# Forward pass through hybrid attention, pooling, sparse attention and mixture-of-experts layers

A Trainium2 kernel in Tile, and a series of changes to it. Each change is traced through the code, then its result is given.

The kernel runs 256 tokens of width 1024 through hybrid layers, a pooling layer with a feed-forward layer, sparse attention, and a mixture of eight experts. Weights come from HBM in pieces of up to `[128, 2048]` through `wload`, into `raw` tiles or into extra tiles that `K.spare` hands out by the load count, and `W` splits each of its pieces into a high and a low part for TensorE. In the expert layer `run_experts` is a generator: five heavy experts run step by step, `hook` prepares later experts, and the three light experts advance between steps from rows gathered into box tiles. ScalarE and VectorE evacuate the PSUM banks. Tracked accesses order the engines, and a tile whose tag has no free slot waits until the tile holding one has been released.

## The inputs

The reference program's inputs, by name, type and shape:

~~~text
x: float32 [1, 256, 1024]
norm1_g: float32 [2, 1024]
w_in: float32 [2, 1024, 3600]
conv_w: float32 [2, 5, 1024]
gate_i_b: float32 [2, 8]
gate_f_b: float32 [2, 8]
head_norm_g: float32 [2, 512]
w_out: float32 [2, 1024, 1024]
norm2_g: float32 [2, 1024]
w_up: float32 [2, 1024, 4096]
w_down: float32 [2, 4096, 1024]
final_g: float32 [1024]
ln_g_2: float32 [2, 2, 1024]
ln_b_2: float32 [2, 2, 1024]
pool_w_2: float32 [1, 4, 256, 256]
pool_scale_2: float32 [1, 1024]
nsa_w_in_2: float32 [1, 1024, 2608]
nsa_pe_k_2: float32 [1, 32, 64]
nsa_w1_k_2: float32 [1, 2048, 128]
nsa_w2_k_2: float32 [1, 128, 64]
nsa_pe_v_2: float32 [1, 32, 64]
nsa_w1_v_2: float32 [1, 2048, 128]
nsa_w2_v_2: float32 [1, 128, 64]
nsa_w_out_2: float32 [1, 1024, 1024]
ffn_w_gu_2: float32 [1, 1024, 5632]
ffn_w_down_2: float32 [1, 2816, 1024]
moe_router_2: float32 [1, 1024, 8]
moe_w_gu_2: float32 [1, 8, 1024, 7168]
moe_w_down_2: float32 [1, 8, 3584, 1024]
~~~

## The kernel

This version passes the check below. Parts that the changes do not touch are left out, as marked.

~~~python
import math
from contextlib import ExitStack
import numpy as np
import concourse.bass as bass
import concourse.tile as tile
from concourse import mybir
from concourse.bass import ds
F32 = mybir.dt.float32
F32R = mybir.dt.float32r
BF16 = mybir.dt.bfloat16
I32 = mybir.dt.int32
AF = mybir.ActivationFunctionType
OP = mybir.AluOpType
AX = mybir.AxisListType
T, D = 256, 1024
KT = D // 128
ALPHA = 4.0 ** 0.25
NEG = -1.0e30
BIG = 3.0e38
POOL_W = (2, 4, 8, 16)
FE = 3584
FF2 = 2816
NE = 8
# ... lines 24 to 41 left out
def _consts():
# ... lines 43 to 63 left out
    A = np.zeros((4, T, T))
# ... lines 65 to 72 left out
    ccos, csin = np.tile(ccos, (1, 4)), np.tile(csin, (1, 4))
# ... lines 74 to 87 left out
    c4 = _pack([("su", su[:128, :128]), ("iota", np.tile(i[:128], (128, 1))),
                ("tri", np.tile(tri.reshape(1, 64), (128, 1))),
                ("first", np.tile([1000.0] + [0.0] * 7, (128, 1))),
                ("lim", np.array([[128.0, 192, 128, 256, 256, 64, 32, 256]])),
                ("i8", np.tile(np.arange(8), (128, 1))),
                ("i8p", np.tile(np.repeat(np.arange(8), 8), (128, 1)))])
# ... lines 94 to 97 left out
def wide(pool, n, size, dt=F32, **kw):
    return pool.tile([128, size // 4], dt, **kw)[:, :n]
def bc(ap, n):
    return ap[..., None].to_broadcast(list(ap.shape) + [n])
def wload(K, src, kt, n, cut=1):
    raw = K.spare.pop(K.loads)() if K.loads in K.spare else K.raw.tile([128, 2048], F32, name="raw", tag="raw")
# ... lines 104 to 111 left out
def wsplit(K, v, kt, n, perm=None, cut=1):
    nc = K.nc
    hi = K.hl.tile([128, 2048], F32R, name="whi", tag="whi")[:, :kt * n].rearrange("p (k n) -> p k n", k=kt)
    lo = K.hl.tile([128, 2048], F32R, name="wlo", tag="wlo")[:, :kt * n].rearrange("p (k n) -> p k n", k=kt)
# ... lines 116 to 129 left out
class Raw:
    def __init__(self, K, src, kt, n):
        self.per = min(kt, 2048 // n)
        self.parts = [wload(K, src[:, k:k + self.per, :], self.per, n) for k in range(0, kt, self.per)]
    def __call__(self, k, c0, c1):
        return self.parts[k // self.per][:, k % self.per, c0:c1]
class W:
    def __init__(self, K, src, kt, n, perm=None, per=None, cut=1):
# ... lines 138 to 140 left out
        for k0 in range(0, kt, per):
            q = min(per, kt - k0)
            self.parts.append(wsplit(K, wload(K, src[:, k0:k0 + q, :], q, n, cut), q, n, perm, cut))
    def __call__(self, k, c0, c1):
        hi, lo = self.parts[k // self.per]
        return hi[:, k % self.per, c0:c1], lo[:, k % self.per, c0:c1]
class Packed:
    def __init__(self, ap, per, k0=0, k1=None, n=slice(None)):
        self.ap, self.per, self.k0, self.n = ap, per, k0, n
    def __getitem__(self, at):
# ... lines 151 to 157 left out
def rows_kt(src):
    return src.rearrange("(k p) n -> p k n", p=128)
# ... lines 160 to 163 left out
def bank(K, tag):
    return K.ps.tile([128, 512], F32, name=tag, tag=tag, bufs=K.banks[tag])
def any_bank(K):
    K.flip = not K.flip
    return bank(K, "mm" if K.flip else "mx")
def evac_hl(K, dst_hi, dst_lo, ps):
    return (K.nc.scalar.activation(dst_hi, ps, AF.Copy),
            K.nc.vector.tensor_tensor(dst_lo, ps, dst_hi.bitcast(F32), op=OP.subtract))
def transpose_hl(K, xT, src, t, nk, k0=0):
    for q in range(0, nk, 4):
        n = min(4, nk - q)
# ... lines 175 to 180 left out
def inv_sqrt(K, out, in_):
    n = in_.shape[1]
    return K.nc.gpsimd.tensor_tensor(out, in_, K.mhalf[:in_.shape[0], 0:1].to_broadcast([in_.shape[0], n]), op=OP.pow)
def row_bc(K, pool, src, n, name=None, tag=None, tile=None):
    t = pool.tile([128, n], F32, name=name, tag=tag or name) if tile is None else tile
# ... lines 186 to 188 left out
def rms_factor(K, x, fill=None):
    nc = K.nc
    ss = K.xp.tile([128, 4], F32, name="ss", tag="ss", bufs=2)
    junk = K.xp.tile([128, 512], BF16, name="junk", tag="junk")
# ... lines 193 to 205 left out
def layer_norm(K, pool, x, g, b, out, fill=None, done=None, hold=()):
    nc = K.nc
    st = pool.tile([128, 16], F32, name="lnst", tag="lnst", bufs=2)
    mv = pool.tile([128, 4], F32, name="lnmv", tag="lnmv", bufs=2)
# ... lines 210 to 224 left out
    return last
def out_rows(K, wo, yT, k0, nk, x, scale=None, ws=None, tiles=(0, 1)):
    ws = ws or [W(K, wo[:, q:q + 2, :], 2, 1024) for q in range(k0, k0 + nk, 2)]
    for t in tiles:
# ... lines 229 to 237 left out
class Halves:
    def __init__(self, pool, name):
        self.h = [pool.tile([128, KT // 2, 2, T], F32R, name=f"{name}{q}", tag=f"{name}{q}") for q in range(2)]
# ... lines 241 to 246 left out
def new_xT(pool, name="xT"):
    return Halves(pool, name)
def tok(xT, k, t):
    return xT[:, k, 0, t * 128:(t + 1) * 128], xT[:, k, 1, t * 128:(t + 1) * 128]
def chan(xT, k):
    return xT[:, k, 0, :], xT[:, k, 1, :]
def gemm_cm(K, ps, w, c0, m, xT, nk=KT):
    for k in range(nk):
        mm3(K.nc, ps, w(k, c0, c0 + m), chan(xT, k), k == 0, k == nk - 1)
def gemm_tm(K, ps, w, c0, n, xT, t, nk=KT, k0=0, first=True, last=True):
    for k in range(nk):
        mm3(K.nc, ps, tok(xT, k0 + k, t), w(k, c0, c0 + n), first and k == 0, last and k == nk - 1)
def residual(K, x, acc, t, scale):
    def fill(h):
        o = x[:, t, h * 512:(h + 1) * 512]
        K.nc.vector.scalar_tensor_tensor(o, o, scale, acc[t][h], op0=OP.mult, op1=OP.add)
    return fill
def acc_banks(K):
    return [[bank(K, "acc") for _ in range(2)] for _ in range(2)]
def down_chunk(K, acc, w, hT, nk, first, last, tiles=(0, 1)):
    for t in tiles:
        for h in range(2):
            gemm_tm(K, acc[t][h], w, h * 512, 512, hT, t, nk=nk, first=first, last=last)
def rope_cm(K, pool, ps, cos, sin, perm, out, name="rp", scale=1.0, tag="mm"):
    nc = K.nc
    n = ps.shape[1]
    if tag is None:
        sw = pool.tile([128, n], F32, name=name + "r", tag=name + "r", bufs=2)
# ... lines 275 to 280 left out
    raw = pool.tile([128, n], F32, name=name + "r", tag=name + "r", bufs=2)
    nc.scalar.activation(raw, ps, AF.Copy, scale=scale)
    sw = bank(K, tag)[:, :n]
    nc.tensor.matmul(sw, perm, raw, start=True, stop=True)
    tmp = pool.tile([128, n], F32, name=name + "t", tag=name + "t", bufs=1)
    nc.vector.tensor_tensor(tmp, sw, sin, op=OP.mult)
    nc.vector.tensor_tensor(out, raw, cos, op=OP.mult)
    nc.vector.tensor_tensor(out, out, tmp, op=OP.add)
def small(K, c0, size, n):
    c = K.small_at[c0] = (K.small_at.get(c0, 0) + n) % size
    return K.small[:, c0 + c:c0 + c + n]
def softmax_rows(K, pool, s, mask, out, lsum):
    nc = K.nc
    mn = small(K, 0, 8, 1)
    nc.vector.tensor_tensor_reduce(out, s, mask, 1.0, BIG, op0=OP.add, op1=OP.min, accum_out=mn)
    nc.scalar.activation(out, out, AF.Exp, bias=mn, scale=-1.0, accum_out=lsum)
def dilated_half(K, pool, cst, qT, kT, v, yT, hq):
    nc = K.nc
    yA = pool.tile([128, 2, 256], F32, name="yA", tag="hm", bufs=2)
    lsum = pool.tile([128, 2, 4], F32, name="lsum", bufs=2)
    lc = cst("lc")
    po = bank(K, "mx").rearrange("p (t h d) -> p t h d", t=2, h=4)
    for hh in range(4):
        h = hq * 4 + hh
        pb = 64 * (h % 2)
        ps = bank(K, "acc")
        pt = ps.rearrange("p (j i) -> p j i", j=2)
        pT = pool.tile([128, 2, 256], F32, name="pT", bufs=2)
        sm = pool.tile([128, 2, 256], F32, name="sm", bufs=2)
        for t in range(2):
            s = ps[:, t * 256:(t + 1) * 256]
            nc.tensor.matmul(s, qT[pb:pb + 64, h // 2, t * 128:(t + 1) * 128], kT[pb:pb + 64, h // 2, :],
                             start=True, stop=True)
            softmax_rows(K, pool, s, lc[:, t * 256:(t + 1) * 256], sm[:, t, :], lsum[:, t, hh:hh + 1])
        for t in range(2):
            for j in range(2):
                nc.tensor.transpose(pt[:, j, t * 128:(t + 1) * 128], sm[:, t, j * 128:(j + 1) * 128], K.ident)
        if hh % 2:
            nc.vector.tensor_copy(pT, pt)
        else:
            nc.scalar.activation(pT, pt, AF.Copy)
        for t in range(2):
            for j in range(2):
                nc.tensor.matmul(po[:, t, hh, :], pT[:, j, t * 128:(t + 1) * 128],
                                 v[:, j, h * 64:(h + 1) * 64], start=j == 0, stop=j == 1)
    nc.vector.reciprocal(lsum, lsum)
    for t in range(2):
        nc.vector.tensor_tensor(yA[:, t, :].rearrange("p (h d) -> p h d", h=4), po[:, t], bc(lsum[:, t, :], 64),
                                op=OP.mult)
    rows_T(K, yT, [yA[:, t, :] for t in range(2)], 2, 4 + 2 * hq)
def rows_T(K, yT, src, nk, k0, tiles=(0, 1)):
    ps = bank(K, "mx")[:, :nk * 256].rearrange("p (k i) -> p k i", k=nk)
    for k in range(nk):
        for t in tiles:
            K.nc.tensor.transpose(ps[:, k, t * 128:(t + 1) * 128], src[t][:, k * 128:(k + 1) * 128], K.ident)
    c = slice(tiles[0] * 128, (tiles[-1] + 1) * 128)
    evac_hl(K, yT[:, k0:k0 + nk, 0, c], yT[:, k0:k0 + nk, 1, c], ps[:, :, c])
def conv_silu(K, pool, ps, taps, out):
    nc = K.nc
    y = pool.tile([128, 256], F32, name="cy", tag="rpr", bufs=2)
# ... lines 341 to 347 left out
    e = pool.tile([128, 256], F32, name="ce", bufs=2)
    nc.scalar.activation(e, y, AF.Tanh)
    nc.vector.scalar_tensor_tensor(out, e, 1.0, y, op0=OP.add, op1=OP.mult)
def gate_rows(K, pool, cst, gT, S):
# ... lines 352 to 355 left out
    ga = pool.tile([128, 4, 256], F32, name="ga", tag="qa")
    gb = pool.tile([128, 4, 256], F32, name="gb", tag="qb")
    gm = pool.tile([36, 256], F32, name="gm")
# ... lines 359 to 361 left out
    R = lambda q: gm if q == M else (ga if q < 4 else gb)[:36, q % 4, :]
# ... lines 363 to 388 left out
    col = pool.tile([128, 2, 2, 36], F32, name="gcol", bufs=1)
    nc.vector.tensor_copy(col, pt)
    S.col, S.M = col, R(M)
def mlstm_head(K, pool, cst, qT, kT, v1, gs, S, yT, h):
# ... lines 393 to 402 left out
    w = pool.tile([128, 6, 128], F32, name="mw", tag="mw", bufs=2)
# ... lines 404 to 416 left out
    hm = pool.tile([128, 2, 2, 128], F32, name="hm", tag="hm", bufs=2)
    ss = pool.tile([128, 3, 2], F32, name="mss", bufs=2)
    for t in range(2):
        po = bank(K, "acc")[:, :258].rearrange("p (d c) -> p d c", d=2)
        for d in range(2):
            if t == d:
                nc.tensor.matmul(po[:, d, :], wd[:, d, t], v1[:, t, h, :], start=True, stop=True)
            else:
                nc.tensor.matmul(po[:, d, :], wo[:, d], v1[:, d, h, :], start=True, stop=False)
                nc.tensor.matmul(po[:, d, :], wd[:, d, t], v1[:, t, h, :], start=False, stop=True)
        dn = small(K, 8, 8, 2)
        en = S.col[:, 1, t, :].rearrange("p (d c) -> p d c", c=4)[:, 0:9:8, h]
        nc.vector.scalar_tensor_tensor(dn, po[:, :, 128], -1.0, en, op0=OP.mult, op1=OP.max)
        nc.vector.tensor_tensor(dn, po[:, :, 128], dn, op=OP.max)
        nc.vector.reciprocal(dn, dn)
        o = hm[:, 0, t, :]
        nc.scalar.activation(o, po[:, 0, 0:128], AF.Copy, scale=dn[:, 0:1])
        nc.vector.scalar_tensor_tensor(o, po[:, 1, 0:128], dn[:, 1:2], o, op0=OP.mult, op1=OP.add)
        nc.scalar.activation(hm[:, 1, t, :], o, AF.Square, accum_out=ss[:, 0, t:t + 1])
    nc.vector.tensor_scalar(ss[:, 1, :], ss[:, 0, :], 4.0 / 128, 4e-6, op0=OP.mult, op1=OP.add)
# ... lines 437 to 442 left out
def first_weights(K, A, L):
    return W(K, rows_kt(A["w_in"][L])[:, :, 1024:1536], KT, 512, per=2 if L == 0 else None)
def hybrid_layer(K, x, L, A, cst, prm, n2g, gbias, rs, wv, late, pool2, ahead):
    nc = K.nc
    w_in = rows_kt(A["w_in"][L])
    with ExitStack() as es:
        pool = es.enter_context(K.tc.tile_pool(name=f"hy{L}", reuse_waits="tile", bufs=1))
        xn = pool.tile([128, 2, D], F32, name="xn", tag="xn")
        yT = new_xT(pool, name="yT")
        v1 = pool.tile([128, 2, 4, 129], F32, name="v1")
# ... lines 453 to 473 left out
        gT = pool.tile([16, 256], F32, name="gT")
        nc.scalar.activation(gT, ps, AF.Identity, bias=gbias[:, L:L + 1])
        S = Ctx()
        gate_rows(K, pool, cst, gT, S)
        K.hold = []
        gs = pool.tile([128, 2, 512], F32, name="gs", tag="gs")
        hg = row_bc(K, pool, A["head_norm_g"][L], 512, "hg")
        def gate_out(t, ps):
            nc.scalar.activation(gs[:, t, :], ps, AF.Tanh, scale=0.5)
            nc.vector.scalar_tensor_tensor(gs[:, t, :], gs[:, t, :], 1.0, hg, op0=OP.add, op1=OP.mult)
        mqk = pool.tile([128, 2, 4, 256], F32, name="mqk", tag="xn")
# ... lines 485 to 492 left out
        def head(h):
            mlstm_head(K, pool, cst, mqk[0], mqk[1], v1, gs, S, yT, h)
        wo = rows_kt(A["w_out"][L])
        av = pool.tile([128, 2, 512], F32, name="av")
        qk = [pool.tile([128, 4, 256], F32, name=nm, tag=tg) for nm, tg in (("aqT", "qa"), ("akT", "qb"))]
        def attn_qk(n, hq):
            c = (2064, 2576)[n] + hq * 256
            w = W(K, w_in[:, :, c:c + 256], KT, 256)
            for b in range(2):
                ps = bank(K, "mm")[:, :256]
                gemm_cm(K, ps, w, b * 128, 128, xT)
                rope_cm(K, pool, ps, cst("cos"), cst("sin"), cst("perm"), qk[n][:, hq * 2 + b, :],
                        scale=-0.125 if n == 0 else 1.0, tag=None if n else "mm")
        def attend(hq):
            dilated_half(K, pool, cst, qk[0], qk[1], av, yT, hq)
        mlstm_qk(0)
# ... lines 509 to 522 left out
    junk = pool.tile([128, D], F32, name="sq")
    relu = lambda: pool.tile([128, 512], F32, name="relu", bufs=2)
# ... lines 525 to 545 left out
    NF = 8
    def up(f):
        w = w0 if f == 0 else W(K, wu[:, :, f * 512:(f + 1) * 512], KT, 512)
        K.hold = K.hold if f == 0 else []
        hT = pool.tile([128, 4, 2, T], F32R, name="hT", bufs=2)
# ... lines 551 to 560 left out
    def down(f, hT, *t):
        w = W(K, wd[:, f * 4:f * 4 + 4, :], 4, 1024)
        return lambda *t: down_chunk(K, acc, w, hT, 4, f == 0, f == NF - 1, t)
# ... lines 564 to 577 left out
def pool_ahead(K, A, pool):
    nc = K.nc
    P = Ctx()
# ... lines 581 to 587 left out
    pc = pool.tile([128, C2.shape[1]], F32, name="poolc")
# ... lines 589 to 593 left out
def pool_mix(K, x, rs, P, pool):
# ... lines 595 to 597 left out
    x0 = pool.tile([128, 2, D], F32, name="x0")
# ... lines 599 to 615 left out
        def fill(h):
            o = x0[:, t, h * 512:(h + 1) * 512]
            nc.vector.scalar_tensor_tensor(o, o, ALPHA, pg[h], op0=OP.mult, op1=OP.add)
# ... lines 619 to 621 left out
def ffn_layer(K, x, A, hold):
    nc = K.nc
    with ExitStack() as es:
        pool = es.enter_context(K.tc.tile_pool(name="ffn", reuse_waits="tile", bufs=1))
# ... lines 626 to 640 left out
        NF = FF2 // 256
        def first():
            hT = pool.tile([128, 2, 2, T], F32R, name="hT", bufs=3)
            sg = pool.tile([128, 512], F32, name="sg", bufs=2)
# ... lines 645 to 652 left out
        def up(f):
            w1 = W(K, wg[:, :, f * 256:(f + 1) * 256], KT, 256)
            w2 = W(K, wg[:, :, FF2 + f * 256:FF2 + (f + 1) * 256], KT, 256)
            hT = pool.tile([128, 2, 2, T], F32R, name="hT", bufs=3)
# ... lines 657 to 660 left out
            sg = pool.tile([128, 512], F32, name="sg", bufs=2)
# ... lines 662 to 667 left out
        def down(f, hT):
            w = W(K, wd[:, f * 2:f * 2 + 2, :], 2, 1024)
            return lambda *t: down_chunk(K, acc, w, hT, 2, f == 0, f == NF - 1, t)
# ... lines 671 to 685 left out
def causal_group(K, pool, diag, q, k, v, po, tiles):
    nc = K.nc
    ls = pool.tile([128, 2, 4], F32, name="nls", bufs=4)
    c0, c1 = 128 * tiles[0], 384 if tiles[-1] else 128
    for i in range(4):
        ps = pt = bank(K, "acc")
        sm = pool.tile([128, 384], F32, name="nsm", bufs=3)
        pT = pool.tile([128, 384], F32, name="npT", bufs=2)
# ... lines 694 to 710 left out
def gated(K, pool, yg, po, r, first, tiles=(0, 1)):
# ... lines 712 to 716 left out
    tmp = pool.tile([128, 2, 4, 64], F32, name="ntmp", bufs=2)[:, s]
    K.nc.vector.tensor_tensor(tmp, po, bc(r, 64), op=OP.mult)
    K.nc.vector.tensor_tensor(yg, yg, tmp, op=OP.add)
def compressed_pair(K, pool, cst, qT, gp, kcb, vcb, gcol, yg, first):
# ... lines 721 to 726 left out
    sc = pool.tile([128, 2, 8, 32], F32, name="sc", bufs=1)
    cv = cst("cv").rearrange("p (t n) -> p t n", t=2)[:, :, None, :].to_broadcast([128, 2, 8, 32])
    nc.vector.tensor_tensor(sc, ps.rearrange("p t a i n -> p t (a i) n"), cv, op=OP.add)
    mx = pool.tile([128, 3, 2, 8], F32, name="cmx", bufs=2)
# ... lines 731 to 738 left out
    pcT = pool.tile([128, 512], F32, name="pcT", tag="kcr", bufs=1)
# ... lines 740 to 751 left out
def nsa_layer(K, x, A, route):
    nc = K.nc
    with ExitStack() as es:
        pool = es.enter_context(K.tc.tile_pool(name="nsa", reuse_waits="tile", bufs=1))
        qT = pool.tile([128, 2, 4, 256], F32, name="qT")
        yg = [pool.tile([128, 2, 4, 64], F32, name=f"yg{g}") for g in range(4)]
        lg, lb = (pool.tile([128, D], F32, name=n) for n in ("lng", "lnb"))
        vv = [pool.tile([128, 2, 4, 64], F32, name=f"vv{n}") for n in range(2)]
        ct = pool.tile([128, C3.shape[1]], F32, name="c3")
        cst = lambda n: ct[:O3[n][1], O3[n][0]:O3[n][0] + O3[n][2]]
        small = wide(pool, 160, 640 + 128, name="small")
        yTs = [pool.tile([128, 2, 2, T], F32R, name=f"yT{n}") for n in range(2)]
# ... lines 764 to 777 left out
        kT = [pool.tile([128, 2, 256], F32, name=f"kT{n}") for n in range(2)]
        gc = pool.tile([128, 2, 48], F32, name="gc")
        gcol = gc.rearrange("p t (h b) -> p t h b", b=3)
        kcb = pool.tile([128, 2, 2, 32], F32, name="kcb")
        vcb = pool.tile([128, 4, 4, 64], F32, name="vcb")
# ... lines 783 to 787 left out
        def gates():
# ... lines 789 to 791 left out
            gt = pool.tile([128, 2, 256], F32, name="gt", tag="kcr", bufs=1)[:48, 0, :]
# ... lines 793 to 805 left out
        def hidden(n):
# ... lines 807 to 810 left out
            rb = pool.tile([128, 2, 256], F32, name="kcr", tag="kcr", bufs=1)
# ... lines 812 to 815 left out
            blk = pool.tile([128, 16, 4, 15], F32, name="blk", bufs=1)
# ... lines 817 to 831 left out
            h = pool.tile([128, 60], F32, name=f"hid{n}")
            e = pool.tile([128, 60], F32, name="hide", bufs=2)
            hr = pool.tile([128, 60], F32, name="hidr", bufs=2)
# ... lines 835 to 838 left out
        def compressed():
            nc.gpsimd.memset(kcb, 0.0)
            nc.gpsimd.memset(vcb, 0.0)
            w2d = pool.tile([128, 2, 64], F32, name="w2d")
# ... lines 843 to 846 left out
            kc = pool.tile([128, 60], F32, name="kc")
# ... lines 848 to 899 left out
        S = Route(K, A) if route else None
# ... lines 901 to 906 left out
    def __init__(self, tile):
        self.tile, self.at = tile, 0
# ... lines 909 to 916 left out
class Route:
    def __init__(self, K, A):
        nc = K.nc
        self.K, self.off, n = K, {}, C4.shape[1]
        self.sc = sc = Scratch(K.xTp.tile([128, KT * T], F32, name="route", tag="xT0"))
        self.xT = K.xTp.tile([128, KT, T], F32, name="rxT", tag="xT1")
# ... lines 923 to 926 left out
        onsu = K.xp.tile([128, 256], F32R, name="onsu", tag="junk")
# ... lines 928 to 932 left out
        self.msk = K.xp.tile([128, 2, 8], F32R, name="msk", tag="msk")
# ... lines 934 to 961 left out
    def place(self, t):
        K, nc, Q, m = self.K, self.K.nc, self.Q, self.msk
        pr = bank(K, "acc")[:, :8]
        if t:
            nc.tensor.matmul(pr, self.on, m[:, 0, :], start=True, stop=False)
        ranked = nc.tensor.matmul(pr, self.su, m[:, t, :], start=t == 0, stop=True)
        nc.vector.tensor_tensor(Q[:, 2 + t, :], pr, self.off[t], op=OP.add)
        if t:
            pl = bank(K, "acc")[:, :8]
            for q in range(2):
                nc.tensor.matmul(pl, self.on, m[:, q, :], start=q == 0, stop=q == 1)
            nc.vector.tensor_copy(Q[:, 1, :], pl)
        return ranked
def route_order(K, pool, S):
    nc = K.nc
    sc, Q, lg, cst = S.sc, S.Q, S.lg, S.cst
    f = sc(2, 2, 8)
    for r in range(2):
        nc.vector.tensor_scalar(f[:, r], S.rk, float(r), None, op0=OP.is_equal)
    top = sc(2, 2, 8)
    sm = sc(6, 2)
    for r in range(2):
        nc.vector.tensor_tensor(top[:, r], f[:, r], lg, op=OP.mult)
        nc.vector.tensor_reduce(sm[:, r, :], top[:, r], axis=AX.X, op=OP.add)
    nc.vector.tensor_tensor(sm[:, 2, :], sm[:, 1, :], sm[:, 0, :], op=OP.subtract)
    nc.scalar.activation(sm[:, 2, :], sm[:, 2, :], AF.Exp)
    nc.vector.tensor_scalar(sm[:, 3, :], sm[:, 2, :], 1.0, None, op0=OP.add)
    nc.vector.reciprocal(sm[:, 3, :], sm[:, 3, :])
    nc.vector.tensor_tensor(sm[:, 4, :], sm[:, 2, :], sm[:, 3, :], op=OP.mult)
    nc.vector.tensor_tensor(Q[:, 4:6, :], f[:, 0], bc(sm[:, 3, :], 8), op=OP.mult)
    nc.vector.tensor_tensor(top[:, 0], f[:, 1], bc(sm[:, 4, :], 8), op=OP.mult)
    nc.vector.tensor_tensor(Q[:, 4:6, :], Q[:, 4:6, :], top[:, 0], op=OP.add)
    cnt = sc(8)
    nc.vector.tensor_tensor(cnt, Q[:, 1, :], cst("first"), op=OP.add)
    ca = cnt[:, :, None].to_broadcast([128, 8, 8])
    cb = cnt[:, None, :].to_broadcast([128, 8, 8])
    gt, ge = sc(8, 8), sc(8, 8)
    nc.vector.tensor_tensor(gt, cb, ca, op=OP.is_gt)
    nc.vector.tensor_tensor(ge, cb, ca, op=OP.is_equal)
    nc.vector.tensor_tensor(ge, ge, cst("tri").rearrange("p (a b) -> p a b", a=8), op=OP.mult)
    nc.vector.tensor_tensor(gt, gt, ge, op=OP.add)
    pos = sc(8)
    nc.vector.tensor_reduce(pos, gt, axis=AX.X, op=OP.add)
    nc.vector.tensor_tensor(ge, pos[:, None, :].to_broadcast([128, 8, 8]),
                            cst("i8p").rearrange("p (a b) -> p a b", a=8), op=OP.is_equal)
    R = wide(pool, 48, 192 + 64, name="R").rearrange("p (a b) -> p a b", a=6)
    for q in range(6):
        nc.vector.tensor_tensor(gt, ge, Q[:, q:q + 1, :].to_broadcast([128, 8, 8]), op=OP.mult)
        nc.vector.tensor_reduce(R[:, q, :], gt, axis=AX.X, op=OP.add)
    ri = pool.tile([1, 17], I32, name="ri")
    nc.vector.tensor_copy(ri[:, 0:16], R[0:1, 0:2, :].rearrange("p a b -> p (a b)"))
    ov = sc(9)[0:1]
    nc.vector.tensor_tensor(ov[:, 0:8], R[0:1, 1, :], cst("lim")[0:1, :], op=OP.is_gt)
    nc.vector.tensor_reduce(ov[:, 8:9], ov[:, 0:8], axis=AX.X, op=OP.max)
    nc.vector.tensor_copy(ri[:, 16:17], ov[:, 8:9])
    cw = pool.tile([128, 8, 2, 2], F32R, name="cw")
    for t in range(2):
        nc.vector.tensor_copy(cw[:, :, t, 0], R[:, 4 + t, :])
        nc.vector.tensor_tensor(cw[:, :, t, 1], R[:, 4 + t, :], cw[:, :, t, 0].bitcast(F32), op=OP.subtract)
    return R, ri, cw
class Tile:
    def __init__(self, s0, kind):
        self.s0, self.kind = s0, kind
        self.m = {"f": 128, "h": 64, "s": 64, "q": 32}[kind]
        self.full = kind in "sq"
        self.xg, self.P, self.sb, self.sg, self.hT = None, None, False, {}, {}
    def take(self, o):
        self.xg, self.PT, self.cs = o.xg, o.PT, o.cs
def buffer(K, pool, name, i, shape, dt, bufs):
    b = K.boxes.get(name)
    return b[i % len(b)] if b else pool.tile(shape, dt, name=name, bufs=bufs)
def select(K, pool, R, p, tl, tiles=(0, 1)):
    nc = K.nc
    if tl.P is None:
        tl.P = pool.tile([128, 2, 128], F32, name="P", bufs=2)
        tl.Pr = pool.tile([128, 2, 128], F32R, name="Pr", bufs=2)
    m = tl.m
    src = K.iota[:, None, :m].to_broadcast([128, 128 // m, m])
    for t in tiles:
        K.last = nc.vector.tensor_scalar(tl.P[:, t, :].rearrange("p (a b) -> p a b", b=m), src, float(tl.s0),
                                R[:, 2 + t, p:p + 1], op0=OP.add, op1=OP.is_equal)
    if 1 in tiles:
        K.last = nc.vector.tensor_copy(tl.Pr, tl.P)
def gather(K, pool, x, R, cw, p, tl, n):
    gather_x(K, pool, x, R, p, tl, n)
    gather_w(K, pool, cw, p, tl, n)
def gather_x(K, pool, x, R, p, tl, n, between=None):
    half = tl.kind == "h"
    dbl = 2 if n == 0 else 1
    nc = K.nc
    m = tl.m
    xg = buffer(K, pool, f"xg{n}", 0, *([[128, KT, m], F32] if tl.full else [[128, KT, m // 64, 128], F32R]), dbl)
    if between is None:
        if tl.P is None:
            select(K, pool, R, p, tl)
        steps = [(k, t) for k in range(KT) for t in range(2)]
    else:
        select(K, pool, R, p, tl, [0])
        K.hold_at[K.loads + 2] = [K.last]
        steps = [(k, t) for t in range(2) for k in range(KT)]
    ps = {}
    hold = []
    for k, t in steps:
        if between is not None and (k, t) == (4, 0):
            hold = [between()]
            select(K, pool, R, p, tl, [1])
        if t == 0 and k % 4 == 0:
            ps[k] = bank(K, "mm")[:, :4 * m].rearrange("p (a b) -> p a b", a=4)
        k0 = k - k % 4
        with behind(K, hold):
            nc.tensor.matmul(ps[k0][:, k % 4, :], x[:, t, k * 128:(k + 1) * 128], tl.P[:, t, :m],
                             start=t == 0 and (between is None or k % 4 == 0),
                             stop=t == 1 and (between is None or k % 4 == 3))
        if t == 0 or k % 4 < 3:
            continue
        if tl.full:
            nc.scalar.activation(xg[:, k0:k0 + 4, :], ps[k0], AF.Copy)
        elif half:
            evac_hl(K, xg[:, k0:k0 + 4, 0, 0:64], xg[:, k0:k0 + 4, 0, 64:128], ps[k0])
        else:
            evac_hl(K, xg[:, k0:k0 + 4, 0, :], xg[:, k0:k0 + 4, 1, :], ps[k0])
    tl.xg = xg
def gather_w(K, pool, cw, p, tl, n):
    nc = K.nc
    dbl = 2 if n == 0 else 1
    Pr = tl.Pr
    pp = bank(K, "mm")
    for t in range(2):
        nc.tensor.matmul(pp[:, t * 128:(t + 1) * 128], Pr[:, t, :], K.identr, start=True, stop=True)
    for t in range(2):
        nc.tensor.matmul(pp[:, 256:258], Pr[:, t, :], cw[:, p, t, :], start=t == 0, stop=t == 1)
    tl.PT = pool.tile([128, 256], F32R, name=f"PT{n}", bufs=dbl)
    K.flip8 = (K.flip8 + 1) % 8
    tl.cs = K.cs[:, K.flip8:K.flip8 + 1]
    nc.scalar.activation(tl.PT, pp[:, 0:256], AF.Copy)
    nc.vector.tensor_reduce(tl.cs, pp[:, 256:258], axis=AX.X, op=OP.add)
# ... lines 1098 to 1104 left out
def prod_full(K, tl, ps, c, x, w, start, stop):
    K.nc.tensor.matmul(ps[tl.m * c:tl.m * c + tl.m], x, w, start=start, stop=stop)
def fold(K, pool, a, ps, m=64):
    K.nc.scalar.activation(a, ps[64:128, :], AF.Copy)
    K.nc.vector.tensor_tensor(a, ps[0:64, :], a, op=OP.add)
    if m == 32:
        b = pool.tile([32, 512], F32, name="fq")
        K.nc.scalar.activation(b, a[32:64], AF.Copy)
        K.nc.vector.tensor_tensor(a[0:32], a[0:32], b, op=OP.add)
    return a[:m]
# ... lines 1115 to 1119 left out
def run_experts(K, pool, A, x, R, ri, cw, y, experts, hook=None, last=False):
    nc = K.nc
    NF = FE // 512
    def begin(E):
# ... lines 1124 to 1129 left out
        E.gu = [Packed(gu[c], 4) for c in range(2 * NF)]
        E.dn = Packed(A["moe_dn"][ds(e, 1)].rearrange("o b p (k n) -> (o b) p k n", k=2), 2)
        for n, tl in enumerate(E.tiles):
            tl.n, tl.g = (f"l{E.p}", "l") if tl.full else (n, n)
        enter(E, 0)
    def enter(E, n):
        if E.tiles[n].xg is None:
            gather(K, pool, x, R, cw, E.p, E.tiles[n], E.tiles[n].n)
    def load(kind, E, f):
        B = Raw if E.full else W
        return B(K, E.gu[f + NF * kind], KT, 512) if kind < 2 else B(K, E.dn[:, f * 4:f * 4 + 4, :], 4, 1024)
    def take(kind, E, f):
        got.append((kind, E, f))
        if (kind, E, f) not in blocks:
            blocks[kind, E, f] = load(kind, E, f)
        return blocks.pop((kind, E, f))
    def ahead():
        n = order.index(got[-1]) + 1
        if n < len(order) and not order[n][1].full:
            blocks[order[n]] = load(*order[n])
    def up1(E, f):
        w = take(0, E, f)
        for tl in E.tiles:
            ps = bank(K, "mm")
            for k in range(KT):
                if tl.full:
                    G = 128 // tl.m
                    prod_full(K, tl, ps, k % G, tl.xg[:, k], w(k, 0, 512), k < G, k >= KT - G)
                else:
                    prod(K, tl, ps, tl.xg[:, k], w(k, 0, 512), k == 0, k == KT - 1)
            a = buffer(K, pool, f"sg{tl.g}", E.p * NF + f, [128, 512], F32, 2)
            nc.scalar.activation(a[:tl.m], fold(K, pool, a[:64], ps, tl.m) if tl.m < 128 else ps, AF.Silu)
            tl.sg[f] = a
    def up2(E, f):
        w = take(1, E, f)
        for tl in E.tiles:
            ps = bank(K, "mm")
            for k in range(KT):
                if tl.full:
                    G = 128 // tl.m
                    prod_full(K, tl, ps, k % G, tl.xg[:, k], w(k, 0, 512), k < G, k >= KT - G)
                else:
                    prod(K, tl, ps, tl.xg[:, k], w(k, 0, 512), k == 0, k == KT - 1)
            m = tl.m
            u = ps if m == 128 else fold(K, pool, pool.tile([64, 512], F32, name="fu"), ps, m)
            nc.vector.tensor_tensor(tl.sg[f][:m], u, tl.sg[f][:m], op=OP.mult)
    def mid(E, f):
        for tl in E.tiles:
# ... lines 1178 to 1184 left out
            if tl.full:
                nc.vector.tensor_copy(h, pt)
            elif m == 64:
                evac_hl(K, h[:, :, 0, 0:64], h[:, :, 0, 64:128], pt)
            else:
                evac_hl(K, h[:, :, 0, :], h[:, :, 1, :], pt)
            tl.hT[f] = h
    def down(E, f):
        w = take(2, E, f)
        for tl in E.tiles:
            if tl.full:
                if f == 0:
                    tl.acc = [bank(K, "acc") for _ in range(2)]
# ... lines 1198 to 1233 left out
    def weigh(tl, halves=(0, 1)):
        if K.weighed is not None and K.weighed[0] is not tl:
            K.weighed[1]()
        K.weighed = tl, lambda: combine(tl, halves)
        a, b = K.ye
        for h in halves:
            o = slice(h * 512, (h + 1) * 512)
            nc.scalar.activation(a[:, o], tl.acc[h], AF.Copy, scale=tl.cs)
            nc.vector.scalar_tensor_tensor(b[:, o], tl.acc[h], tl.cs, a[:, o].bitcast(F32),
                                           op0=OP.mult, op1=OP.subtract)
        tl.y = a, b
# ... lines 1245 to 1256 left out
    def settle():
        if late:
            combine(late.pop(0))
        if late:
            weigh(late[0])
    steps = [(E, f) for E in experts for f in range(NF)]
    late, begun, blocks, got = [], set(), {}, []
    N = len(steps)
    order = [(kind, *steps[i - (kind == 2) * 2]) for i in range(N + 2) for kind in range(3)
             if (i < N if kind < 2 else i >= 2 and not (last and i == N + 1))]
    for i in range(N + 2):
        for E, f in steps[i:i + 3]:
            if id(E) not in begun:
                begun.add(id(E))
                begin(E)
        if i < N:
            E, f = steps[i]
            if f == 0:
                for n in range(1, len(E.tiles)):
                    enter(E, n)
            up1(E, f)
            ahead()
            yield E, f
        if hook is not None:
            hook(i)
        if 1 <= i <= N:
            mid(*steps[i - 1])
        settle()
        if i < N:
            up2(E, f)
            ahead()
            yield E, f
        if i >= 2:
            E, f = steps[i - 2]
            if last and i == N + 1:
                finish(E, f)
                break
            down(E, f)
            if f == NF - 1:
                while late:
                    settle()
                late = list(E.tiles)
                weigh(late[0])
            ahead()
            yield E, f
    while late:
        settle()
def moe_layer(K, x, A, out, ps1, S):
    nc = K.nc
    with ExitStack() as es:
        pool = es.enter_context(K.tc.tile_pool(name="moe", reuse_waits="tile", bufs=1))
        K.cs, K.flip8 = pool.tile([128, 8], F32, name="cs"), 0
        K.identr = pool.tile([128, 128], F32R, name="identr")
        F0, F1 = (0, "f"), (128, "f")
        H = lambda s0: (s0, "h")
        NF = FE // 512
        with K.tc.tile_pool(name="exp", reuse_waits="tile", bufs=1) as ep:
            ps1.close()
            K.ps = es.enter_context(K.tc.tile_pool(name="psx", reuse_waits="tile", bufs=1,
                                                   space=bass.MemoryType.PSUM))
            K.banks = {"mm": 4, "acc": 4}
            spare = [("xg0", 2), ("more", 1), ("box0", 1), ("box1", 1), ("box2", 1)]
            for q in range(56):
                for n in range(q > 0, (5, 3)[q] if q < 2 else 2):
                    K.spare[K.loads + (8 if q == 0 else 12 + 8 * q) + n] = lambda n=n: ep.tile(
                        [128, 2048], F32, name=f"spare{n}", tag=spare[n][0], bufs=spare[n][1])
            K.iota = S.cst("iota")
            E = [Expert(p, t) for p, t in enumerate(([F0], [F0, H(128)], [F0], [F0], [F0], [(0, "s")], [(0, "q")], [(0, "q")]))]
            gather_x(K, ep, x, S.Q, 0, E[0].tiles[0], 0, lambda: S.place(1))
            K.hold_at[K.loads + 3] = [K.last]
            R, ri, cw = route_order(K, pool, S)
            nc.vector.tensor_copy(K.identr, K.ident)
            gather_w(K, ep, cw, 0, E[0].tiles[0], 0)
            K.iota = K.xp.tile([128, 256], F32, name="iota", tag="junk")[:, :128]
            nc.vector.tensor_copy(K.iota, S.cst("iota"))
            y = K.xTp.tile([128, 2, D], F32, name="y", tag="xT0")
            ye = K.xTp.tile([128, 2, D], F32R, name="ye", tag="xT1")
            K.ye, K.weighed = (ye[:, 0], ye[:, 1]), None
            for t in range(2):
                nc.vector.tensor_scalar(y[:, t, :], x[:, t, :], ALPHA, None, op0=OP.mult)
            go = lambda *a: run_experts(K, ep, A, x, R, ri, cw, y, *a)
            E[1].tiles[1].sb = True
            ahead = [(1, 0), (1, 1)]
            slots = {6: 0, 7: 32, 5: 64}
            def few():
                b = ep.tile([128, 2048], F32, name="box2", tag="box2")
                xg = b[:, 0:1024].rearrange("p (k m) -> p k m", m=128)
                K.boxes["sgl"] = [b[:, c:c + 512] for c in (1024, 1536)]
                P = b[:, 1536:1792].rearrange("p (t m) -> p t m", t=2)
                for p, c in slots.items():
                    tl = E[p].tiles[0]
                    select(K, ep, R, p, tl)
                    for t in range(2):
                        nc.vector.tensor_copy(P[:, t, c:c + tl.m], tl.P[:, t, :tl.m])
                    gather_w(K, ep, cw, p, tl, f"l{p}")
                    tl.xg = xg[:, :, c:c + tl.m]
                for k0 in range(0, KT, 4):
                    ps = bank(K, "mm").rearrange("p (a b) -> p a b", a=4)
                    for k in range(k0, k0 + 4):
                        for t in range(2):
                            nc.tensor.matmul(ps[:, k % 4, :], x[:, t, k * 128:(k + 1) * 128], P[:, t, :],
                                             start=t == 0, stop=t == 1)
                    nc.scalar.activation(xg[:, k0:k0 + 4, :], ps, AF.Copy)
            def boxes():
                b = [ep.tile([128, 2048], t, name=f"box{n}", tag=f"box{n}") for n, t in enumerate((F32R, F32))]
                K.boxes["xg1"] = [b[0][:, 0:1024].rearrange("p (k o m) -> p k o m", o=1, m=128)]
                K.boxes["hT1"] = [b[0][:, c:c + 512].rearrange("p (k o m) -> p k o m", o=1, m=128) for c in (1024, 1536)]
                K.boxes["sg1"], K.boxes["sacc"] = [b[1][:, c:c + 512] for c in (0, 512)], [b[1][:, 1024:2048]]
            def hook(i):
                if i == 3:
                    few()
                if i == 4:
                    boxes()
                if 3 <= i < len(ahead) + 3:
                    p, n = ahead[i - 3]
                    select(K, ep, R, p, E[p].tiles[n])
                if 4 <= i < len(ahead) + 4:
                    p, n = ahead[i - 4]
                    gather(K, ep, x, R, cw, p, E[p].tiles[n], n)
            light, done, due = go([E[6], E[7], E[5]]), 0, 0.0
            rate = (0.4, 1.4, 0.48, 0.48, 0.48)
            for e, f in go([E[q] for q in (0, 1, 2, 3, 4)], hook, True):
                if E[5].tiles[0].xg is not None:
                    due += rate[e.p]
                while done < int(due) and next(light, None):
                    done += 1
            for _ in light:
                pass
            over = nc.values_load(ri[0:1, 16:17], min_val=0, max_val=1)
# ... lines 1386 to 1390 left out
        with K.tc.tile_pool(name="fin", reuse_waits="tile", bufs=1) as fp:
            g = row_bc(K, fp, A["ln_g_2"][1, 1], D, "lng")
            b = row_bc(K, fp, A["ln_b_2"][1, 1], D, "lnb")
            o = fp.tile([128, 2, D], F32, name="o")
# ... lines 1395 to 1400 left out
def build(tc, A, out, stage=None):
    nc = tc.nc
    K = Ctx()
    K.lo = nc.vector
    K.tc, K.nc, K.hold, K.hold_at, K.spare, K.loads, K.line, K.boxes = tc, nc, [], {}, {}, 0, [], {}
    with ExitStack() as es:
        K.cons = es.enter_context(tc.tile_pool(name="cons", reuse_waits="tile", bufs=1))
        K.xp = es.enter_context(tc.tile_pool(name="xp", reuse_waits="tile", bufs=1))
        K.raw = es.enter_context(tc.tile_pool(name="raw", reuse_waits="tile", bufs=7))
        K.hl = es.enter_context(tc.tile_pool(name="hl", reuse_waits="tile", bufs=4))
        dense = es.enter_context(ExitStack())
        K.xTp = dense.enter_context(tc.tile_pool(name="xT", reuse_waits="tile", bufs=1))
        K.banks, K.flip = {"mm": 2, "mx": 2, "acc": 4}, False
        K.ident = K.cons.tile([128, 128], F32, name="ident")
        nc.scalar.dma_start(K.ident, A["ident"])
        K.small, K.small_at = K.cons.tile([128, 16], F32, name="small"), {}
        half = K.cons.tile([128, 4], F32, name="mhalf")
        K.mhalf = half[:, 0:1]
        nc.vector.memset(K.mhalf, -0.5)
        nc.scalar.activation(half[:, 1:2], K.mhalf, AF.Square)
        ps1 = es.enter_context(ExitStack())
        K.ps = ps1.enter_context(tc.tile_pool(name="ps", reuse_waits="tile", bufs=4, space=bass.MemoryType.PSUM))
        x = K.xp.tile([128, 2, D], F32, name="x", tag="x")
# ... lines 1424 to 1428 left out
        with ExitStack() as ms:
            mlp = lambda: ms.enter_context(tc.tile_pool(name="mlp", reuse_waits="tile", bufs=1))
            if stage in (None, "hyb"):
                cp = ms.enter_context(tc.tile_pool(name="c1", reuse_waits="tile", bufs=1))
                ct = cp.tile([128, C1.shape[1]], F32, name="c1")
                cst = lambda n: (sel if n in O0 else ct)[:(O0 | O1)[n][1], (O0 | O1)[n][0]:(O0 | O1)[n][0] + (O0 | O1)[n][2]]
                prm = K.cons.tile([128, 80], F32, name="prm")
                sel = K.cons.tile([128, 72], F32, name="sel")
                n2g = K.cons.tile([128, 16], F32, name="n2g")
# ... lines 1438 to 1445 left out
                with ExitStack() as m0:
                    rs, wv = hybrid_layer(K, x, 0, A, cst, prm, n2g, gb, rs, None, consts,
                                          lambda: m0.enter_context(tc.tile_pool(name="mlp0", reuse_waits="tile", bufs=1)),
# ... lines 1449 to 1460 left out
        S = None
        if stage in (None, "nsa"):
            x, S = nsa_layer(K, x, A, stage is None)
        if stage in (None, "moe"):
            if S is None:
                S = Route(K, A)
# ... lines 1467 to 1471 left out
_INS = ["x", "norm1_g", "w_in", "head_norm_g", "w_out", "w_up", "w_down", "final_g",
        "ln_g_2", "ln_b_2", "pool_w_2", "pool_scale_2", "nsa_w_in_2", "nsa_w1_k_2", "nsa_w2_k_2",
        "nsa_w1_v_2", "nsa_w2_v_2", "nsa_w_out_2", "ffn_w_gu_2", "ffn_w_down_2"]
def arrays_of(inputs):
    f = lambda a: np.ascontiguousarray(np.asarray(a))
    a = {n: f(inputs[n]) for n in _INS}
    a["conv"] = f(np.asarray(inputs["conv_w"]).reshape(2 * 5 * 8, 128).T)
    a["n2g"] = f(np.asarray(inputs["norm2_g"]).reshape(16, 128).T)
    a["gate_b"] = f(np.concatenate([np.asarray(inputs["gate_i_b"]), np.asarray(inputs["gate_f_b"])], 1).T)
    a["nsa_small"] = f(np.concatenate([np.asarray(inputs[f"nsa_w2_{s}_2"])[0] for s in "kv"]
                                      + [np.asarray(inputs[f"nsa_pe_{s}_2"])[0].reshape(16, 128).T for s in "kv"], 1))
    a["moe_gu"] = f(np.asarray(inputs["moe_w_gu_2"])[0].reshape(NE, 2, 4, 128, 14, 512)
                    .transpose(0, 4, 1, 3, 2, 5).reshape(NE, 14, 2, 128, 2048))
    a["moe_dn"] = f(np.asarray(inputs["moe_w_down_2"])[0].reshape(NE, 14, 2, 128, 1024)
                    .transpose(0, 1, 3, 2, 4).reshape(NE, 14, 128, 2048))
    a["router"] = f(np.asarray(inputs["moe_router_2"])[0].reshape(8, 128, 8).transpose(1, 0, 2))
    a["ident"], a["c0"], a["c1"], a["c2"], a["c3"], a["c4"] = IDENT, C0, C1, C2, C3, C4
    return a
def kernel(**inputs):
    import concourse.bacc as bacc
    from concourse.bass_utils import run_bass_kernel_spmd
    nc = bacc.Bacc("TRN2", target_bir_lowering=False, num_devices=1, dynamic_dma_scratch_size=256)
    arrays, A = {}, {}
    for name, a in arrays_of(inputs).items():
        arrays[f"in_{name}_dram"] = a
        A[name] = nc.dram_tensor(f"in_{name}_dram", a.shape, mybir.dt.from_np(a.dtype), kind="ExternalInput").ap()
    out = nc.dram_tensor("out_0_dram", (1, T, D), F32, kind="ExternalOutput").ap()
    with tile.TileContext(nc, schedule_with_timeline_sim=True) as tc:
        build(tc, A, out)
    r = run_bass_kernel_spmd(nc, [arrays], core_ids=[0])
    return r.results[0]["out_0_dram"]
~~~

## The check

Each version is built for the chip and then run in the instruction-level simulator with its race detector on. The run must end, and the outputs must be finite and agree with the reference within bounds. A version can fail by a data race (a PSUM bank conflict among them), a semaphore race, a deadlock, NaN or inf, wrong values, a read of memory that it has not written, or a refusal by the build. The simulator fills memory that was never written with NaN and refuses most reads of bytes that still belong to an earlier tile. Tile gives a tile its slot at its first write; tiles of one tag take their slots in the order in which the code first writes them, while other ready work may be reordered; a deadlock over slots is found when the kernel is built.

## Change 1, to the kernel above

~~~diff
--- before.py
+++ after.py
@@ -1284,7 +1284,6 @@
         settle()
         if i < N:
             up2(E, f)
-            ahead()
             yield E, f
         if i >= 2:
             E, f = steps[i - 2]
@@ -1297,7 +1296,6 @@
                     settle()
                 late = list(E.tiles)
                 weigh(late[0])
-            ahead()
             yield E, f
     while late:
         settle()
~~~

In `run_experts` the calls to `ahead()` that follow `up2` and `down` are removed, so only the one after `up1` still loads the next block early. Two things are to be checked: whether the tiles that `K.spare` hands out by `K.loads` still get their slots without waiting on later work around `few()` and `boxes()`, and whether every `take` still receives the block of its own kind, expert and step.

Every block is two `wload` calls, because a `[128, 2048]` tile holds four of eight 512-wide rows or two of four 1024-wide ones. Counted from the setup of `K.spare`, steps 0 and 1 use loads 0 to 7. Step 2 uses 8 to 13, the last two in `down`. Step 3 uses 14 to 17 before `hook(3)` and 18 and 19 after it. Step 4 uses 20 to 23 before `hook(4)`. Key 12 is the only `box2` spare and precedes `few()`; keys 10, 11 and 22 carry `box0` and `box1` and precede `boxes()`. From key 29 on only `more` is named, and each such tile is split or multiplied in the code before the next is written.

After `up1` the last entry of `got` is `(0, E, f)`, and `order` lists `(1, E, f)` directly behind it. `ahead()` stores that block, and `up2` of the same step pops that key. `ahead()` never stores kinds 0 and 2, so `take` loads them under their own key. The stored block holds two of four `whi` and `wlo` slots; light experts use `Raw` and need none.

Verdict: it passes the check.

Result: the version passed the check.

## Change 2, to the kernel above

~~~diff
--- before.py
+++ after.py
@@ -1161,7 +1161,7 @@
             nc.scalar.activation(a[:tl.m], fold(K, pool, a[:64], ps, tl.m) if tl.m < 128 else ps, AF.Silu)
             tl.sg[f] = a
     def up2(E, f):
-        w = take(1, E, f)
+        w = (Raw if E.full else W)(K, E.gu[NF + f], KT, 512)
         for tl in E.tiles:
             ps = bank(K, "mm")
             for k in range(KT):
@@ -1190,7 +1190,7 @@
                 evac_hl(K, h[:, :, 0, :], h[:, :, 1, :], pt)
             tl.hT[f] = h
     def down(E, f):
-        w = take(2, E, f)
+        w = (Raw if E.full else W)(K, E.dn[:, f * 4:f * 4 + 4, :], 4, 1024)
         for tl in E.tiles:
             if tl.full:
                 if f == 0:
~~~

`up2` and `down` now load their weights directly, while `up1` still uses `take` and the calls to `ahead()` remain. Two things are to be checked: whether blocks that `ahead()` stores in `blocks` and nobody takes leave their `raw`, `whi` and `wlo` slots free for later loads, and whether the changed count in `K.loads` still maps each `K.spare` tile to a slot free in time.

`got` now grows only in `up1`, so at all three calls of a step `ahead()` finds `(0, E, f)` last and loads `(1, E, f)` again under the same key. The two `wsplit` calls of such a block consume its raw tiles and write two `whi` and two `wlo` tiles that no product reads. A tile's slot is released when all its accesses are done, and here the last one is in `wsplit`. The entry in `blocks` is a Python reference and holds no slot, so later blocks wait on no later instruction. `up2` and `down` use the same slices of `E.gu` and `E.dn` as `load`.

Each block is two loads. Steps 0 and 1 make four blocks each, loads 0 to 7 and 8 to 15. Step 2 makes six, loads 16 to 27, and step 3 uses 28 to 31 before `hook(3)`. Keys 8 to 12 all fall in step 1; key 22, the second `box0` tile, falls in step 2. Each box spare is thus written and split before `few()` in step 3 and `boxes()` in step 4. Keys from 29 on name only `more`, whose previous tile is consumed earlier in the code.

Verdict: it passes the check.

Result: the version passed the check.

## Change 3, on top of change 2

~~~diff
--- before.py
+++ after.py
@@ -286,12 +286,9 @@
     nc.vector.tensor_tensor(tmp, sw, sin, op=OP.mult)
     nc.vector.tensor_tensor(out, raw, cos, op=OP.mult)
     nc.vector.tensor_tensor(out, out, tmp, op=OP.add)
-def small(K, c0, size, n):
-    c = K.small_at[c0] = (K.small_at.get(c0, 0) + n) % size
-    return K.small[:, c0 + c:c0 + c + n]
 def softmax_rows(K, pool, s, mask, out, lsum):
     nc = K.nc
-    mn = small(K, 0, 8, 1)
+    mn = pool.tile([128, 1], F32, name="mn", bufs=4)
     nc.vector.tensor_tensor_reduce(out, s, mask, 1.0, BIG, op0=OP.add, op1=OP.min, accum_out=mn)
     nc.scalar.activation(out, out, AF.Exp, bias=mn, scale=-1.0, accum_out=lsum)
 def dilated_half(K, pool, cst, qT, kT, v, yT, hq):
@@ -424,7 +421,7 @@
             else:
                 nc.tensor.matmul(po[:, d, :], wo[:, d], v1[:, d, h, :], start=True, stop=False)
                 nc.tensor.matmul(po[:, d, :], wd[:, d, t], v1[:, t, h, :], start=False, stop=True)
-        dn = small(K, 8, 8, 2)
+        dn = pool.tile([128, 2], F32, name="dn", bufs=4)
         en = S.col[:, 1, t, :].rearrange("p (d c) -> p d c", c=4)[:, 0:9:8, h]
         nc.vector.scalar_tensor_tensor(dn, po[:, :, 128], -1.0, en, op0=OP.mult, op1=OP.max)
         nc.vector.tensor_tensor(dn, po[:, :, 128], dn, op=OP.max)
@@ -1135,20 +1132,8 @@
     def enter(E, n):
         if E.tiles[n].xg is None:
             gather(K, pool, x, R, cw, E.p, E.tiles[n], E.tiles[n].n)
-    def load(kind, E, f):
-        B = Raw if E.full else W
-        return B(K, E.gu[f + NF * kind], KT, 512) if kind < 2 else B(K, E.dn[:, f * 4:f * 4 + 4, :], 4, 1024)
-    def take(kind, E, f):
-        got.append((kind, E, f))
-        if (kind, E, f) not in blocks:
-            blocks[kind, E, f] = load(kind, E, f)
-        return blocks.pop((kind, E, f))
-    def ahead():
-        n = order.index(got[-1]) + 1
-        if n < len(order) and not order[n][1].full:
-            blocks[order[n]] = load(*order[n])
     def up1(E, f):
-        w = take(0, E, f)
+        w = (Raw if E.full else W)(K, E.gu[f], KT, 512)
         for tl in E.tiles:
             ps = bank(K, "mm")
             for k in range(KT):
@@ -1260,10 +1245,8 @@
         if late:
             weigh(late[0])
     steps = [(E, f) for E in experts for f in range(NF)]
-    late, begun, blocks, got = [], set(), {}, []
+    late, begun = [], set()
     N = len(steps)
-    order = [(kind, *steps[i - (kind == 2) * 2]) for i in range(N + 2) for kind in range(3)
-             if (i < N if kind < 2 else i >= 2 and not (last and i == N + 1))]
     for i in range(N + 2):
         for E, f in steps[i:i + 3]:
             if id(E) not in begun:
@@ -1275,7 +1258,6 @@
                 for n in range(1, len(E.tiles)):
                     enter(E, n)
             up1(E, f)
-            ahead()
             yield E, f
         if hook is not None:
             hook(i)
@@ -1284,7 +1266,6 @@
         settle()
         if i < N:
             up2(E, f)
-            ahead()
             yield E, f
         if i >= 2:
             E, f = steps[i - 2]
@@ -1297,7 +1278,6 @@
                     settle()
                 late = list(E.tiles)
                 weigh(late[0])
-            ahead()
             yield E, f
     while late:
         settle()
@@ -1307,6 +1287,7 @@
         pool = es.enter_context(K.tc.tile_pool(name="moe", reuse_waits="tile", bufs=1))
         K.cs, K.flip8 = pool.tile([128, 8], F32, name="cs"), 0
         K.identr = pool.tile([128, 128], F32R, name="identr")
+        K.iota = pool.tile([128, 128], F32, name="iota")
         F0, F1 = (0, "f"), (128, "f")
         H = lambda s0: (s0, "h")
         NF = FE // 512
@@ -1316,19 +1297,17 @@
                                                    space=bass.MemoryType.PSUM))
             K.banks = {"mm": 4, "acc": 4}
             spare = [("xg0", 2), ("more", 1), ("box0", 1), ("box1", 1), ("box2", 1)]
-            for q in range(56):
-                for n in range(q > 0, (5, 3)[q] if q < 2 else 2):
-                    K.spare[K.loads + (8 if q == 0 else 12 + 8 * q) + n] = lambda n=n: ep.tile(
+            for q in range(44):
+                for n in range(q > 0, 5 if q < 2 else 2):
+                    K.spare[K.loads + 7 + 9 * q + n] = lambda n=n: ep.tile(
                         [128, 2048], F32, name=f"spare{n}", tag=spare[n][0], bufs=spare[n][1])
-            K.iota = S.cst("iota")
+            nc.vector.tensor_copy(K.iota, S.cst("iota"))
             E = [Expert(p, t) for p, t in enumerate(([F0], [F0, H(128)], [F0], [F0], [F0], [(0, "s")], [(0, "q")], [(0, "q")]))]
             gather_x(K, ep, x, S.Q, 0, E[0].tiles[0], 0, lambda: S.place(1))
             K.hold_at[K.loads + 3] = [K.last]
             R, ri, cw = route_order(K, pool, S)
             nc.vector.tensor_copy(K.identr, K.ident)
             gather_w(K, ep, cw, 0, E[0].tiles[0], 0)
-            K.iota = K.xp.tile([128, 256], F32, name="iota", tag="junk")[:, :128]
-            nc.vector.tensor_copy(K.iota, S.cst("iota"))
             y = K.xTp.tile([128, 2, D], F32, name="y", tag="xT0")
             ye = K.xTp.tile([128, 2, D], F32R, name="ye", tag="xT1")
             K.ye, K.weighed = (ye[:, 0], ye[:, 1]), None
@@ -1406,14 +1385,13 @@
     with ExitStack() as es:
         K.cons = es.enter_context(tc.tile_pool(name="cons", reuse_waits="tile", bufs=1))
         K.xp = es.enter_context(tc.tile_pool(name="xp", reuse_waits="tile", bufs=1))
-        K.raw = es.enter_context(tc.tile_pool(name="raw", reuse_waits="tile", bufs=7))
+        K.raw = es.enter_context(tc.tile_pool(name="raw", reuse_waits="tile", bufs=5))
         K.hl = es.enter_context(tc.tile_pool(name="hl", reuse_waits="tile", bufs=4))
         dense = es.enter_context(ExitStack())
         K.xTp = dense.enter_context(tc.tile_pool(name="xT", reuse_waits="tile", bufs=1))
         K.banks, K.flip = {"mm": 2, "mx": 2, "acc": 4}, False
         K.ident = K.cons.tile([128, 128], F32, name="ident")
         nc.scalar.dma_start(K.ident, A["ident"])
-        K.small, K.small_at = K.cons.tile([128, 16], F32, name="small"), {}
         half = K.cons.tile([128, 4], F32, name="mhalf")
         K.mhalf = half[:, 0:1]
         nc.vector.memset(K.mhalf, -0.5)
@@ -1490,7 +1468,7 @@
 def kernel(**inputs):
     import concourse.bacc as bacc
     from concourse.bass_utils import run_bass_kernel_spmd
-    nc = bacc.Bacc("TRN2", target_bir_lowering=False, num_devices=1, dynamic_dma_scratch_size=256)
+    nc = bacc.Bacc("TRN2", target_bir_lowering=False, num_devices=1)
     arrays, A = {}, {}
     for name, a in arrays_of(inputs).items():
         arrays[f"in_{name}_dram"] = a
~~~

The change removes the remaining block prefetch, replaces the `small` ring with pool tiles, moves `K.iota` into pool `moe`, renumbers `K.spare`, cuts `raw` to five slots and uses the default DMA scratch size. Two things are to be checked: whether all pools fit in SBUF beside that scratch, and whether each spare tile tagged `box0`, `box1` or `box2` is first written before `few()` or `boxes()` claims that tag.

The two slots taken from `raw` are 8 KiB per partition each, together the 16 KiB that the Trainium skill's SBUF page gives for DMA-descriptor scratch. `K.iota` adds 512 bytes. Space is traded for space here; the tags decide.

Keys are now `7 + 9 * q + n`. For `q = 1`, `n` runs from 1 to 4, so key 20 is a second `box2` spare. Without prefetch, at two loads per block, steps 0 to 2 use loads 0 to 13, and step 3 uses 14 to 19 around `hook(3)`. Load 20 is the first half of `up1` in step 4. `few()` has already written its tile into the one `box2` slot.

Load 20 waits for that tile, which experts 6, 7 and 5 read as `tl.xg`. None of them has run: `due` is 0.8 after step 3 and reaches 1.2 at the yield after this `up1`. Their `mm` banks come behind this `up1`'s bank, whose first product needs load 20. The circle is closed. The gathers in `hook(4)` and `hook(5)` queue behind the same bank, keep both `P` slots, and stop expert 2's `select`.

Verdict: it deadlocks.

Result: the version deadlocked.

~~~text
DeadlockException: Deadlock detected!
Tile spare4_10303 (needed by I-10304, InstDMACopy from kernel.py::109) is waiting for a slot of tag 'box2' of pool 'exp' (bufs=1); all of that tag's slots are held by box2_10150.
Tile P_12145 (needed by I-12147, InstTensorScalarPtr from kernel.py::1038) is waiting for a slot of tag 'P' (without tag= or offset=, a tile's tag is its name) of pool 'exp' (bufs=2); all of that tag's slots are held by P_10216, P_10372.
If the tiles on a line above must be live at the same time, raise bufs= for their tag or give some of them another tag.
  line 1477, in kernel: with tile.TileContext(nc, schedule_with_timeline_sim=True) as tc:
~~~
